# A change to a kernel

A Trainium2 kernel in Tile for eight cores. Each change is traced through the code before it is run; then its result is given, and at the end why.

## The inputs

From the reference program:

~~~python
D_MODEL = 1024
BATCH = 1
SEQ = 2048
DEPTH = 1
CONV_WIDTH = D_MODEL // 2
CONV_K = 3
RWKV_WIDTH = D_MODEL - CONV_WIDTH
HEAD_SIZE = 64
RWKV_HEADS = RWKV_WIDTH // HEAD_SIZE
D_DECAY_LORA = 64
D_AAA_LORA = 64
D_GATE_LORA = 128
D_FF = -(-8 * D_MODEL // (3 * 256)) * 256
N_MOD = 6
DEEPNORM_ALPHA = (2.0 * DEPTH) ** 0.25
DEEPNORM_BETA = (8.0 * DEPTH) ** -0.25
LN_EPS = 1e-5
GN_EPS = 64e-5
N_CONV_COLS = 3 * CONV_WIDTH
N_SHIFT_COLS = 3 * RWKV_WIDTH + D_DECAY_LORA + D_AAA_LORA + D_GATE_LORA
N_IN_COLS = N_CONV_COLS + N_SHIFT_COLS
kernel_name = "hymba_conv_rwkv7_deepnorm_adaln"
_drawn_inputs = setup_float32
def setup_float32(seed: int = 0) -> dict:
    key = jax.random.key(0)
    ks = jax.random.split(key, 24)
    def nrm(k, shape, scale):
        return jax.random.normal(k, shape, jnp.float32) * scale
    L, D = DEPTH, D_MODEL
    return {
        "x": nrm(ks[0], (BATCH, SEQ, D), 1.0),
        "c": nrm(ks[1], (BATCH, D), 1.0),
        "w_mod": nrm(ks[2], (L, D, N_MOD * D), 0.1 * D ** -0.5),
        "b_mod": nrm(ks[3], (L, N_MOD * D), 0.02),
        "w_in": nrm(ks[4], (L, D, N_IN_COLS), D ** -0.5),
        "conv_w": nrm(ks[5], (L, CONV_K, CONV_WIDTH), CONV_K ** -0.5),
        "mu_shift": jax.random.uniform(ks[6], (L, N_SHIFT_COLS), jnp.float32),
        "w0": jax.random.uniform(ks[7], (L, RWKV_WIDTH), jnp.float32, -5.0, -1.0),
        "w_decay_up": nrm(ks[8], (L, D_DECAY_LORA, RWKV_WIDTH), 0.1 * D_DECAY_LORA ** -0.5),
        "a0": nrm(ks[9], (L, RWKV_WIDTH), 0.1),
        "a_up": nrm(ks[10], (L, D_AAA_LORA, RWKV_WIDTH), 0.1 * D_AAA_LORA ** -0.5),
        "g_up": nrm(ks[11], (L, D_GATE_LORA, RWKV_WIDTH), D_GATE_LORA ** -0.5),
        "k_k": 0.85 + nrm(ks[12], (L, RWKV_WIDTH), 0.02),
        "k_a": 1.0 + nrm(ks[13], (L, RWKV_WIDTH), 0.02),
        "r_k": nrm(ks[14], (L, RWKV_HEADS, HEAD_SIZE), 0.1),
        "lnx_g": 1.0 + nrm(ks[15], (L, RWKV_WIDTH), 0.02),
        "lnx_b": nrm(ks[16], (L, RWKV_WIDTH), 0.02),
        "w_out": nrm(ks[17], (L, D, D), DEEPNORM_BETA * D ** -0.5),
        "ln1_g": 1.0 + nrm(ks[18], (L, D), 0.02),
        "ln1_b": nrm(ks[19], (L, D), 0.02),
        "w_ffn_in": nrm(ks[20], (L, D, 2 * D_FF), D ** -0.5),
        "w_ffn_out": nrm(ks[21], (L, D_FF, D), DEEPNORM_BETA * D_FF ** -0.5),
        "ln2_g": 1.0 + nrm(ks[22], (L, D), 0.02),
        "ln2_b": nrm(ks[23], (L, D), 0.02),
    }
def setup_float32(seed=0):
    import zlib
    import numpy as np
    out = dict(_drawn_inputs(seed))
    spreads = {}
    factors = {'w_decay_up': 8.0,
     'a0': 7.069,
     'a_up': 7.212,
     'k_k': 32.986,
     'k_a': 8.0,
     'lnx_g': 23.344,
     'lnx_b': 24.348,
     'ln1_g': 2.793,
     'ln1_b': 2.72,
     'ln2_g': 7.95,
     'ln2_b': 8.219}
    for name, (base, spread) in spreads.items():
        noise = np.random.default_rng([zlib.crc32(name.encode()), seed]).standard_normal(out[name].shape)
        drawn = base * np.exp(spread * noise) if base else spread * noise
        out[name] = __import__('jax').numpy.asarray(drawn.astype(out[name].dtype))
    for name, factor in factors.items():
        out[name] = (out[name] * factor).astype(out[name].dtype)
    return out
def setup_inputs():
    return {k: jnp.asarray(v).astype(jnp.bfloat16) for k, v in setup_float32(0).items()}
~~~

## The kernel

This version passes the check below. Parts that the changes do not touch are left out, as marked.

~~~python
from contextlib import contextmanager
import numpy as np
import ml_dtypes
import concourse.bass as bass
import concourse.tile as tile
from concourse import mybir
from concourse.kernels.custom_comms.mesh import tile_mesh_allgather_device
F = mybir.ActivationFunctionType
A = mybir.AluOpType
BF = mybir.dt.bfloat16
F32 = mybir.dt.float32
U8 = mybir.dt.uint8
X = mybir.AxisListType.X
RG = [list(range(8))]
NB = 2
P = 128
ALPHA = 2.0 ** 0.25
LN_EPS = 1e-5
GN_EPS = 64e-5
CDEC = float(np.exp(-0.5))
NFF = 22
MID = 64
def input_shard_spec():
    return {}
def _consts():
# ... lines 26 to 28 left out
    c["ident"] = np.eye(P, dtype=bf)
    lt = (p[:, None] < p[None, :]).astype(np.float32)
    le = (p[:, None] <= p[None, :]).astype(np.float32)
    c["mask4"] = np.concatenate([-lt, le, -lt, le], 1).astype(bf)
    c["sel"] = (p[:, None] // 64 == np.arange(2)[None, :]).astype(bf)
    blk = (p[:, None] // 64 == p[None, :] // 64).astype(np.float32)
    c["cen"] = (np.eye(P, dtype=np.float32) - blk / 64).astype(bf)
    hi = np.float32(ml_dtypes.bfloat16(ALPHA))
    c["alph"] = np.concatenate([np.eye(P) * hi, np.eye(P) * (ALPHA - hi)], 1).astype(bf)
    c["ip"] = (p[:, None] % 64 == np.arange(64)[None, :]).astype(bf)
    mx = np.zeros((P, 7, 64), np.uint8)
    mz = np.zeros((P, 7, 64), np.uint8)
# ... lines 41 to 50 left out
class _K:
    def __init__(self, tc, ins, outs):
        self.tc, self.nc, self.ins, self.out = tc, tc.nc, ins, outs[0]
        self.last = {}
        self.strict, self.pe = False, None
    def mm(self, key, ps, lhsT, rhs, start, stop, skip=False):
        nc, tc = self.nc, self.tc
        i = nc.tensor.matmul(ps, lhsT=lhsT, rhs=rhs, start=start, stop=stop, skip_group_check=skip)
        self._chain(key, i)
        return i
    def tr(self, key, ps, in_):
        n = in_.shape[0]
        i = self.nc.tensor.transpose(ps, in_, self.ident[0:n, 0:n])
        self._chain(key, i)
        return i
    def _chain(self, key, i):
        if self.strict and self.pe is not None:
            self.behind(i, self.pe, "program order")
        self.pe = i
        prev = self.last.get(id(key))
        if prev is not None and prev[0] is key:
            self.tc.add_manual_dep(
                i.ins, prev[1].ins.name,
                mybir.DependencyInfo(mybir.DependencyClass.NoSync, mybir.DependencyReason.DATA),
                reason="bank order")
        self.last[id(key)] = (key, i)
    def ps(self, tag="a", dt=F32):
        pool = {"a": self.psA, "f": self.psF, "t": self.psT}[tag]
        return pool.tile([P, 512 if dt == F32 else 1024], dt, name="ps_" + tag, tag=tag)
    def after(self, i, prev, why):
        self.tc.add_manual_dep(i.ins, prev.ins.name, mybir.DependencyInfo(mybir.DependencyClass.Sync, mybir.DependencyReason.DATA),
                               reason=why)
    def behind(self, i, prev, why):
        self.tc.add_manual_dep(i.ins, prev.ins.name, mybir.DependencyInfo(mybir.DependencyClass.NoSync, mybir.DependencyReason.DATA),
                               reason=why)
    @contextmanager
    def exchange(self, outs):
        with self.tc.collective(replica_groups=RG, shared_outs=[t[:] for t in outs], sems=len(outs)) as cc:
            n = 0
            def gather(src):
                nonlocal n
                inc = cc.remote_dma_broadcast_einops(outs[n][:], src, remote_sem=cc.sems[n], repeat="R p f -> S p R f")
                cc.wait_inc(cc.sems[n], inc, acquire=[outs[n][:]])
                n += 1
            yield gather
    def slot(self, shape):
        return self.s1.tile(shape, BF, name="slot", tag="slot", bufs=self.NS)
    def setup(self):
        nc, ins, s1 = self.nc, self.ins, self.s1
# ... lines 100 to 102 left out
        cst = s1.tile([P, sum(wid.values())], BF, name="cst")
# ... lines 104 to 111 left out
        wm1 = self.s2.tile([P, 8, 256], BF, name="wm1", tag="sc", bufs=2)
        pcr = s1.tile([10, P], BF, name="pcr")
        pcr2 = s1.tile([4, P], BF, name="pcr2")
        warm = s1.tile([P, 1], F32, name="warm")
# ... lines 116 to 121 left out
        xt = s1.tile([P, 2, 1024], BF, name="xt")
        self.x = [xt[:, 0, :], xt[:, 1, :]]
        nc.sync.dma_start(out=xt[:], in_=x[0, bass.ds(pid * 256, 256), :].rearrange("(b p) d -> p b d", p=P))
        xh = self.s2.tile([16, 1024], BF, name="xh", tag="bk", bufs=2)
# ... lines 126 to 129 left out
        wz = s1.tile([P, 256], BF, name="wz")
        nc.vector.memset(wz[:], 0.0)
        def warmup(n):
            wp = self.ps("f")
            for _ in range(n):
                self.mm(wp, wp[:, 0:256], wz[:, 0:P], wz[:], True, True)
# ... lines 136 to 144 left out
        def ldw(nm, t, off, c0, w):
            i = nc.sync.dma_start(out=t[:, :, off:off + w], in_=wi[:, :, c0:c0 + w])
            self.win[nm] = t[:, :, off:off + w]
            return i
        pr = s1.tile([66, P], BF, name="prow")
        rows = {}
        n = 0
        def prow(name, ap, nr, eng=nc.sync):
            nonlocal n
            eng.dma_start(out=pr[n:n + nr, :], in_=ap)
            rows[name] = n
            n += nr
# ... lines 157 to 170 left out
        pm = s1.tile([P, 14], F32, name="pmod")
        nc.vector.tensor_copy(out=pm[:, 0:10], in_=pt[:, 0:10])
        th = s1.tile([P, 8], F32, name="cth")
        nc.scalar.activation(out=th[:], in_=pm[:, 0:8], func=F.Tanh, scale=0.5)
        sg = s1.tile([P, 8], F32, name="csg")
        nc.vector.tensor_scalar(out=sg[:], in0=th[:], scalar1=0.5, scalar2=0.5, op0=A.mult, op1=A.add)
        sc = s1.tile([P, 8], BF, name="csilu")
        nc.vector.tensor_tensor(out=sc[:], in0=sg[:], in1=pm[:, 0:8], op=A.mult)
        def modgather(w, nq, b0, nm):
            mp = self.ps("a")
            for q in range(nq):
                for k in range(8):
                    self.mm(mp, mp[:, q:q + 1], w[:, k, q * P:(q + 1) * P], sc[:, k:k + 1], k == 0, k == 7)
            mloc = s1.tile([P, nq], F32, name="mloc" + nm)
            i = nc.vector.tensor_tensor(out=mloc[:], in0=mp[:, 0:nq], in1=pm[:, b0:b0 + nq], op=A.add)
            mall = self.mall[nm]
            self.gather(mloc[:])
            return mall[:].rearrange("p r f -> p (r f)"), i
        m1, mi = modgather(wm1, 2, 8, "1")
        warmup(14)
        def after(i):
            self.tc.add_manual_dep(i.ins, mi.ins.name, mybir.DependencyInfo(mybir.DependencyClass.Sync, mybir.DependencyReason.DATA),
                                   reason="bulk loads behind the modulation exchange")
        self.sh1 = m1[:, 0:8]
        sc1 = s1.tile([P, 8], F32, name="sc1")
# ... lines 196 to 199 left out
        self.waup = s1.tile([P, 512], BF, name="waup")
        self.gup = s1.tile([P, 512], BF, name="gup")
# ... lines 202 to 207 left out
        self.mx = s1.tile([P, 7, 64], U8, name="mx")
        self.mz = s1.tile([P, 7, 64], U8, name="mz")
# ... lines 210 to 217 left out
        for k, w in (("lnx_g", 512), ("lnx_b", 512), ("ln1_g", 1024), ("ln1_b", 1024)):
            t = s1.tile([P, w], BF, name="bc_" + k)
# ... lines 220 to 227 left out
        pc = s1.tile([P, nrow], F32, name="pcol")
        nc.vector.tensor_copy(out=pc[:], in_=pt[:, 0:nrow])
        self.col = lambda k, j=0, n=1: pc[:, rows[k] + j:rows[k] + j + n]
        ommu = s1.tile([P, 14], F32, name="ommu")
        nc.vector.tensor_scalar(out=ommu[:], in0=self.col("mu", 0, 14), scalar1=-1.0, scalar2=1.0, op0=A.mult, op1=A.add)
        self.ommu = ommu
        self.hb = s1.tile([P, 8], F32, name="hb")
        nc.vector.tensor_scalar(out=self.hb[:], in0=self.col("w0", 0, 8), scalar1=0.5, scalar2=None, op0=A.mult)
        self.ones = s1.tile([P, P], BF, name="ones")
        nc.vector.memset(self.ones[:], 1.0)
        self.m01 = s1.tile([P, 4, 129], BF, name="m01")
# ... lines 239 to 241 left out
    def rsqrt(self, out, in_, n):
        return self.nc.gpsimd.tensor_tensor(out=out, in0=in_, in1=self.mhalf[:, 0:n], op=A.pow)
    def affine_evac(self, out, in_, scale, bias, i):
        if i % 2 == 0:
            self.nc.scalar.activation(out=out, in_=in_, func=F.Identity, scale=scale, bias=bias)
        else:
            self.nc.vector.tensor_scalar(out=out, in0=in_, scalar1=scale, scalar2=bias, op0=A.mult, op1=A.add)
    def stage_x(self):
        nc = self.nc
        hT = self.s2.tile([P, 8, 258], BF, name="hT")
# ... lines 252 to 255 left out
        hh = self.s1.tile([P, 9, 8, 2], BF, name="haloT")
        nc.vector.memset(hh[:, 0, :, :], 0.0)
        sh = self.s1.tile([P, 8, 8, 2], F32, name="haloF")
# ... lines 259 to 271 left out
    def late_setup(self):
        nc, s1 = self.nc, self.s1
        mf = self.mf2
        self.gtb = []
        for gi, q0 in enumerate((0, 24)):
            t = s1.tile([P, 1024], BF, name=f"gtb{gi}")
            for h in range(2):
                dg = self.s2.tile([P, 4, P], BF, name="dg", bufs=2)
                for q in range(4):
                    nc.vector.tensor_scalar(out=dg[:, q, :], in0=self.ident, scalar1=mf[:, q0 + 4 * h + q:q0 + 4 * h + q + 1], scalar2=None, op0=A.mult)
                ps = self.ps("f")
                self.mm(ps, ps[:], self.ones[:], dg[:].rearrange("p a b -> p (a b)"), True, True)
# ... lines 284 to 286 left out
        a2 = s1.tile([P, 8], F32, name="a2")
        b2 = s1.tile([P, 8], F32, name="b2")
        t2 = s1.tile([P, 8], F32, name="t2")
# ... lines 290 to 298 left out
    def proj(self, key, ps_ap, w, c0, n, hT, t0, nt):
        for k in range(8):
            self.mm(key, ps_ap, w[:, k, c0:c0 + n], hT[:, k, t0:t0 + nt], k == 0, k == 7)
    def mixed(self, ci, out, ps, n=P):
        nc = self.nc
        t = self.s2.tile([P, 256], BF, name="mixt", tag="mixt", bufs=2)
        nc.scalar.activation(out=t[:], in_=ps[:, 1:257], func=F.Copy, scale=self.ommu[:, ci:ci + 1])
        nc.vector.scalar_tensor_tensor(out=out, in0=ps[:, 0:256], scalar=self.col("mu", ci), in1=t[:],
                                       op0=A.mult, op1=A.add)
    def stage_proj(self, g):
        s2 = self.s2
        S = self.st[g]
        for nm in "rkv":
            S[nm] = s2.tile([P, 4, P], BF, name=nm + "T", bufs=2)
        def one(w, c0, ci, out):
            ps = self.ps("a")
            self.proj(ps, ps[:, 0:257], self.win[w], c0, P, self.hT, 1, 257)
            self.mixed(ci, out, ps)
# ... lines 317 to 321 left out
        if g == 0:
            self.wa = self.s1.tile([P, 256], BF, name="wa")
            self.sg = self.s1.tile([P, 256], BF, name="sg")
            gl = s2.tile([P, 256], BF, name="gl")
            one("l", 0, 12, self.wa[:])
            self.wt = self.s1.tile([64, 256], BF, name="wt")
# ... lines 328 to 337 left out
    def stage_prep(self, b):
        nc, s2, cst = self.nc, self.s2, self.cst
        S = self.st[b]
        V = nc.vector
# ... lines 342 to 345 left out
        t1 = lambda nm, tag=None: s2.tile([P, 4, P], BF, name=nm, tag=tag or nm, bufs=2)
# ... lines 347 to 352 left out
        lw = s2.tile([P, 4, 129], F32, name="lw", tag="fa", bufs=2)
# ... lines 354 to 367 left out
        s8 = s2.tile([P, 8], F32, name="s8", bufs=2)
        V.tensor_scalar_max(out=s8[:], in0=ss[:, 0:8], scalar1=1e-24)
        r8 = s2.tile([P, 8], BF, name="r8", bufs=2)
        self.rsqrt(r8[:], s8[:], 8)
        yield
        L = s2.tile([P, 4, 129], F32, name="L", tag="fb", bufs=2)
        V.tensor_tensor_scan(out=fl(L), data0=fl(self.m01), data1=fl(lw), initial=0.0, op0=A.add, op1=A.add)
        for j in range(2):
            nc.scalar.activation(out=asg[:, 2 * j:2 * j + 2, :], in_=ap_[:, j * 256:(j + 1) * 256].rearrange("p (a b) -> p a b", a=2),
                                 func=F.Tanh, scale=0.5, bias=self.hb[:, 4 + 2 * b + j:5 + 2 * b + j])
        yield
        V.tensor_tensor(out=lw[:], in0=L[:], in1=L[:, :, MID:MID + 1].to_broadcast([P, 4, 129]), op=A.subtract)
        Ep = s2.tile([P, 4, 129], BF, name="Ep", bufs=2)
        En = s2.tile([P, 4, 129], BF, name="En", bufs=2)
        nc.scalar.activation(out=Ep[:], in_=lw[:], func=F.Exp, scale=-CDEC / 2)
        nc.scalar.activation(out=En[:], in_=lw[:], func=F.Exp, scale=CDEC / 2)
        rb = s2.tile([P, 512], BF, name="rb", tag="sq", bufs=2)
        V.tensor_copy(out=rb[:].rearrange("p (h c) -> p h c", h=8), in_=r8[:].unsqueeze(2).to_broadcast([P, 8, 64]))
        V.tensor_scalar(out=asg[:], in0=asg[:], scalar1=0.5, scalar2=0.5, op0=A.mult, op1=A.add)
        yield
        rp = self.ps("a")
        for j in range(4):
            self.mm(rp, rp[:, j * P:(j + 1) * P], rb[:, j * P:(j + 1) * P], self.ident, True, True)
        eM = s2.tile([P, 4], F32, name="eM", bufs=2)
        eE = s2.tile([P, 4], F32, name="eE", bufs=2)
        eC = s2.tile([P, 4], F32, name="eC", bufs=2)
        nc.scalar.activation(out=eE[:].unsqueeze(2), in_=lw[:, :, 128:129], func=F.Exp, scale=-CDEC / 2)
        nc.scalar.activation(out=eM[:].unsqueeze(2), in_=lw[:, :, 0:1], func=F.Exp, scale=CDEC / 2)
        nc.gpsimd.tensor_tensor(out=eC[:], in0=eE[:], in1=eM[:], op=A.mult)
        S["eM"], S["eC"] = eM, eC
        k2 = t1("k2")
        for j in range(2):
            V.tensor_scalar(out=k2[:, 2 * j:2 * j + 2, :], in0=asg[:, 2 * j:2 * j + 2, :], scalar1=self.col("ka", 2 * b + j),
                            scalar2=self.omka[:, 2 * b + j:2 * b + j + 1], op0=A.mult, op1=A.add)
        V.tensor_tensor(out=k2[:], in0=k2[:], in1=k[:], op=A.mult)
        yield
        AR = s2.tile([P, 4, 2, P], BF, name="AR", bufs=2)
        BT, KT, kkn = t1("BT"), t1("KT"), t1("kkn")
        V.tensor_tensor(out=KT[:], in0=k2[:], in1=En[:, :, 1:129], op=A.mult)
        for j in range(2):
            V.scalar_tensor_tensor(out=h2(kkn, j), in0=rp[:, j * 256:(j + 1) * 256].rearrange("p (a c) -> p a c", a=2),
                                   scalar=self.col("kk", 2 * b + j), in1=h2(k, j), op0=A.mult, op1=A.mult)
        V.tensor_tensor(out=BT[:], in0=kkn[:], in1=asg[:], op=A.mult)
        V.tensor_tensor(out=BT[:], in0=BT[:], in1=En[:, :, 1:129], op=A.mult)
        yield
        V.tensor_tensor(out=AR[:, :, 0, :], in0=kkn[:], in1=Ep[:, :, 0:128], op=A.mult)
        V.tensor_tensor(out=AR[:, :, 1, :], in0=r[:], in1=Ep[:, :, 1:129], op=A.mult)
        Be, Ke = t1("Be"), t1("Ke")
        nc.gpsimd.tensor_tensor(out=Ke[:], in0=KT[:], in1=bc(eE[:]), op=A.mult)
        nc.gpsimd.tensor_tensor(out=Be[:], in0=BT[:], in1=bc(eE[:]), op=A.mult)
        S.update(AR=AR, BT=BT, KT=KT, k2=k2, Be=Be, Ke=Ke)
        yield
    def stage_tok(self, b):
        nc, s2, cst = self.nc, self.s2, self.cst
        S = self.st[b]
        AR, Be, Ke = S["AR"], S["Be"], S["Ke"]
        pa = self.ps("t", BF)
        for j in range(4):
            self.tr(pa, pa[:, j * P:(j + 1) * P], S["v"][:, j, :])
        for j in range(4):
            self.tr(pa, pa[:, 512 + j * P:512 + (j + 1) * P], AR[:, j, 0, :])
        vt = s2.tile([P, 512], BF, name="vt", bufs=2)
        pc = self.ps("f")
        for j in range(4):
            self.mm(pc, pc[:, j * P:(j + 1) * P], S["v"][:, j, :], cst["cen"], True, True)
        vc = s2.tile([P, 512], BF, name="vc", bufs=2)
        nc.scalar.copy(out=vc[:], in_=pc[:])
        nc.scalar.copy(out=vt[:], in_=pa[:, 0:512])
        AM = s2.tile([P, 8, P], BF, name="AM", bufs=2)
        nc.scalar.activation(out=AM[:, :, 0:64], in_=pa[:, 512:1024].rearrange("p (h c) -> p h c", h=8), func=F.Copy, scale=-1.0)
        yield
        pb = self.ps("t", BF)
        for j in range(4):
            self.tr(pb, pb[:, j * P:(j + 1) * P], Be[:, j, :])
        for j in range(4):
            self.tr(pb, pb[:, 512 + j * P:512 + (j + 1) * P], Ke[:, j, :])
        bk = s2.tile([P, 1024], BF, name="bk", bufs=2)
        nc.scalar.copy(out=bk[:], in_=pb[:])
        dg = s2.tile([P, 2, 2, 64], F32, name="ghd", bufs=2)
        nc.gpsimd.tensor_tensor(out=dg[:], in0=self.cst["ip"].unsqueeze(1).unsqueeze(1).to_broadcast([P, 2, 2, 64]),
                                in1=S["eC"][:].rearrange("p (a q) -> p a q", q=2).unsqueeze(3).to_broadcast([P, 2, 2, 64]), op=A.mult)
        S["dg"] = dg
        rk = s2.tile([P, 4, P], BF, name="rkT", bufs=2)
        nc.gpsimd.tensor_tensor(out=rk[:], in0=S["r"][:], in1=S["k2"][:], op=A.mult)
        S.update(vt=vt, AM=AM, bk=bk, vc=vc, rk=rk)
        yield
    def stage_scores(self, b):
        nc, s2 = self.nc, self.s2
        S = self.st[b]
        sc = s2.tile([P, 8, 4, P], BF, name="sc", bufs=2)
        m4 = self.cst["mask4"]
        for h in range(8):
            j, o = h // 2, 64 * (h % 2)
            ps = self.ps("a")
            ar = S["AR"][o:o + 64, j, :, :].rearrange("p a b -> p (a b)")
            self.mm(ps, ps[:, 0:256], S["BT"][o:o + 64, j, :], ar, True, True)
            self.mm(ps, ps[:, 256:512], S["KT"][o:o + 64, j, :], ar, True, True)
            dst = sc[:, h, :, :].rearrange("p a t -> p (a t)")
            if h % 2 == 0:
                nc.vector.tensor_tensor(out=dst, in0=ps[:], in1=m4, op=A.mult)
            else:
                raw = s2.tile([P, 512], BF, name="scraw")
                nc.scalar.copy(out=raw[:], in_=ps[:])
                nc.vector.tensor_tensor(out=dst, in0=raw[:], in1=m4, op=A.mult)
            yield
        S["scA"], S["scR"] = sc[:, :, 0::2, :], sc[:, :, 1::2, :]
    def stage_m1(self, b):
        nc = self.nc
        S = self.st[b]
        mp = self.ps("f")
        for h in range(8):
            self.mm(mp, mp[:, h * 64:(h + 1) * 64], S["scA"][:, h, 1, :], S["vc"][:, h * 64:(h + 1) * 64], True, True)
        nc.scalar.copy(out=S["AM"][:, :, 64:128], in_=mp[:].rearrange("p (h c) -> p h c", h=8))
    def stage_inv(self, b):
        nc, s2 = self.nc, self.s2
        S = self.st[b]
        scA = S["scA"]
        xzu = s2.tile([P, 3, 8, P], BF, name="xzu", tag="xzu", bufs=2)
        Xt, Zt, Ut = xzu[:, 0, :, :], xzu[:, 1, :, :], xzu[:, 2, :, :]
        idb = self.ident.unsqueeze(1).to_broadcast([P, 8, P])
        nc.gpsimd.tensor_copy(out=Xt, in_=idb)
        nc.gpsimd.tensor_copy(out=Zt, in_=idb)
        nc.gpsimd.memset(Ut, 0.0)
        fl = lambda t: t.rearrange("p h c -> p (h c)")
        for l in range(7):
            m = 1 << l
            half = lambda ap, w: ap.rearrange("p (b two m) -> p b two m", two=2, m=m)[:, :, w, :]
            comp = lambda ap: ap.rearrange("p (b m) -> p b m", m=m)
            mask = lambda t: t[:, l, :].rearrange("p (b m) -> p b m", m=m).unsqueeze(1).to_broadcast([P, 8, 64 // m, m])
            half4 = lambda t, w: t.rearrange("p h (b two m) -> p h b two m", two=2, m=m)[:, :, :, w, :]
            comp4 = lambda ap: ap.rearrange("p (h b m) -> p h b m", h=8, m=m)
            up = self.ps("a")
            for h in range(8):
                self.mm(up, up[:, h * 64:(h + 1) * 64], scA[:, h, 0, :], half(Xt[:, h, :], 0), True, True)
            if l == 0:
                nc.vector.copy_predicated(out=half4(Zt, 1), mask=mask(self.mz), data=half4(scA[:, :, 0, :], 1))
                nc.vector.copy_predicated(out=half4(Xt, 0), mask=mask(self.mx), data=comp4(up[:]))
                yield
                continue
            nc.scalar.copy(out=half(fl(Ut), 0), in_=comp(up[:]))
            yield
            if l < 6:
                xp = self.ps("a")
                for h in range(8):
                    self.mm(xp, xp[:, h * 64:(h + 1) * 64], Zt[:, h, :], half(Ut[:, h, :], 0), True, True)
            zp = self.ps("a")
            for h in range(8):
                self.mm(zp, zp[:, h * 64:(h + 1) * 64], Ut[:, h, :], half(Zt[:, h, :], 1), True, True)
            if l < 6:
                nc.vector.copy_predicated(out=half4(Xt, 0), mask=mask(self.mx), data=comp4(xp[:]))
            if l < 5:
                nc.vector.copy_predicated(out=half4(Zt, 1), mask=mask(self.mz), data=comp4(zp[:]))
            else:
                z4 = zp[:].rearrange("p (h b m) -> p h b m", h=8, m=m)
                for blk in range(64 // m):
                    lo = blk * 2 * m
                    nc.scalar.copy(out=Zt[lo:lo + m, :, lo + m:lo + 2 * m], in_=z4[lo:lo + m, :, blk, :])
            yield
        S["Z"] = Zt
    def stage_comp(self, b):
        nc, s2 = self.nc, self.s2
        S = self.st[b]
        scA, scR, vt, bk, AM, Z = S["scA"], S["scR"], S["vc"], S["bk"], S["AM"], S["Z"]
        WU = s2.tile([P, 8, P], BF, name="WU", tag="fa", bufs=2)
        for g in range(2):
            wp = self.ps("a")
            for h in range(4):
                self.mm(wp, wp[:, h * P:(h + 1) * P], Z[:, g * 4 + h, :], AM[:, g * 4 + h, :], True, True)
            dst = WU[:, g * 4:g * 4 + 4, :].rearrange("p h c -> p (h c)")
            if g == 0:
                nc.scalar.copy(out=dst, in_=wp[:])
            else:
                nc.vector.tensor_copy(out=dst, in_=wp[:])
        S["WU"] = WU
        yield
        gp = self.ps("a")
        gx = self.ps("a")
        gh = s2.tile([P, 2, P], BF, name="gh", bufs=2)
        e2 = lambda t: t[:].rearrange("p (a q) -> p a q", q=2)
        bc = lambda ap: ap.unsqueeze(2).to_broadcast([P, 2, 64])
        for jl in range(2):
            for q in (1, 0):
                for hp in range(2):
                    jq = jl * 2 + q
                    h, o = jq * 2 + hp, 64 * hp
                    be, ke = bk[:, h * 64:(h + 1) * 64], bk[:, 512 + h * 64:512 + (h + 1) * 64]
                    w, u, v = WU[:, h, 0:64], WU[:, h, 64:128], vt[:, h * 64:(h + 1) * 64]
                    c = jq * P
                    if q == 1:
                        self.mm(gx, gx[o:o + 64, jl * P + 64:jl * P + 128], w, be, True, True)
                        self.mm(gp, gp[o:o + 64, c + 64:c + 128], be, u, True, True)
                    else:
                        self.mm(gx, gx[o:o + 64, jl * P:jl * P + 64], w, be, True, True)
                        self.mm(gp, gp[o:o + 64, c:c + 128], be, WU[:, h, :], True, True)
                    self.mm(gp, gp[o:o + 64, c + 64:c + 128], ke, v, False, True, True)
        gl = s2.tile([P, 2, 2, 64], BF, name="gloc", bufs=2)
        gx4 = gx[:, 0:256].rearrange("p (j q c) -> p j q c", j=2, q=2)
        t = s2.tile([P, 2, 2, 64], F32, name="ght")
        dg = S["dg"]
        b4 = lambda t_: t_[:].rearrange("p (a q) -> p a q", q=2).unsqueeze(3).to_broadcast([P, 2, 2, 64])
        nc.vector.tensor_tensor(out=t[:], in0=gx4, in1=b4(S["eM"]), op=A.mult)
        nc.vector.tensor_tensor(out=gl[:], in0=t[:], in1=dg[:], op=A.add)
        g0 = s2.tile([P, 2, P], BF, name="g0", bufs=2)
        gp4 = gp[:].rearrange("p (j q c) -> p j q c", j=2, q=2)
        nc.scalar.copy(out=g0[:], in_=gp4[:, :, 0, :])
        yield
        cx = self.ps("a")
        for jl in range(2):
            for hp in range(2):
                o = 64 * hp
                g1t = gl[o:o + 64, jl, 1, :]
                self.mm(cx, cx[o:o + 64, jl * P:jl * P + 64], g0[o:o + 64, jl, 0:64], g1t, True, True)
                self.mm(cx, cx[o:o + 64, jl * P + 64:jl * P + 128], g1t, g0[o:o + 64, jl, 64:128], True, True)
        h1 = s2.tile([P, 2, 64], F32, name="h1")
        nc.scalar.copy(out=h1[:], in_=gp4[:, :, 1, 64:128])
        cx3 = cx[:, 0:256].rearrange("p (j c) -> p j c", j=2)
        tt = s2.tile([P, 2, 64], F32, name="ght2")
        for jl in range(2):
            nc.vector.tensor_scalar(out=tt[:, jl, :], in0=cx3[:, jl, 0:64], scalar1=S["eM"][:, 2 * jl:2 * jl + 1], scalar2=None, op0=A.mult)
            nc.vector.scalar_tensor_tensor(out=gh[:, jl, 0:64], in0=gl[:, jl, 1, :], scalar=S["eC"][:, 2 * jl:2 * jl + 1], in1=tt[:, jl, :],
                                           op0=A.mult, op1=A.add)
        nc.vector.tensor_tensor(out=gh[:, :, 64:128], in0=cx3[:, :, 64:128], in1=h1[:], op=A.add)
        S["gl"], S["g0"] = gl, g0
        S["ghA"] = self.ghA[b]
        self.gather(gh[:].rearrange("p j c -> p (j c)"))
        yield
        qp = self.ps("a")
        for h in range(8):
            j, o = h // 2, 64 * (h % 2)
            self.mm(qp, qp[o:o + 64, j * P:(j + 1) * P], WU[:, h, 0:64], scR[:, h, 0, :], True, True)
        qT = s2.tile([P, 4, P], BF, name="qT", tag="sq", bufs=2)
        nc.vector.tensor_tensor(out=qT[:], in0=qp[:].rearrange("p (j c) -> p j c", j=4), in1=S["AR"][:, :, 1, :], op=A.add)
        S["qT"] = qT
        yield
    def stage_prefix(self, b):
        nc, s2 = self.nc, self.s2
        S = self.st[b]
        g4 = S["ghA"][:].rearrange("p r (j c) -> p r j c", j=2)
        SA = s2.tile([P, 8, 2, 64], BF, name=f"SA{b}", tag=f"SA{b}")
        nc.vector.memset(SA[:, 0, :, :], 0.0)
        self.got = nc.vector.tensor_copy(out=SA[:, 1, :, :], in_=g4[:, 0, :, 64:128])
        def step(dst, gt, s, h):
            ps = self.ps("a")
            for jl in range(2):
                for o in (0, 64):
                    self.mm(ps, ps[o:o + 64, jl * 64:(jl + 1) * 64], gt(jl, o), s[o:o + 64, jl, :], True, True)
            nc.vector.tensor_tensor(out=dst, in0=ps[:, 0:128].rearrange("p (j c) -> p j c", j=2), in1=h, op=A.add)
        for r in range(1, 7):
            step(SA[:, r + 1, :, :], lambda jl, o: g4[o:o + 64, r, jl, 0:64], SA[:, r, :, :], g4[:, r, :, 64:128])
            yield
        sq = s2.tile([P, 2, 2, 64], BF, name="sq2", bufs=2)
        nc.vector.tensor_copy(out=sq[:, 0, :, :].unsqueeze(1), in_=SA[:, bass.ds(self.pidv, 1), :, :])
        step(sq[:, 1, :, :], lambda jl, o: S["gl"][o:o + 64, jl, 0, :], sq[:, 0, :, :], S["g0"][:, :, 64:128])
        yield
        S0 = s2.tile([P, 4, P], BF, name="S0", tag="k2", bufs=2)
        nc.gpsimd.memset(S0[:], 0.0)
        em = S["eM"][:].rearrange("p (a q) -> p q a", q=2).unsqueeze(3)
        s4 = S0[:].rearrange("p (a q) c -> p q a c", q=2)
        for q in range(2):
            for o in (0, 64):
                nc.vector.tensor_tensor(out=s4[o:o + 64, q, :, o:o + 64], in0=sq[o:o + 64, q, :, :],
                                        in1=em[o:o + 64, q, :, :].to_broadcast([64, 2, 64]), op=A.mult)
        S["S0"] = S0
        yield
    def stage_conv(self):
        nc, s2 = self.nc, self.s2
        hT = self.hT
        yT = self.yT
        cwd = s2.tile([P, 12, P], BF, name="cwd", tag="SA0")
        nc.gpsimd.tensor_tensor(out=cwd[:], in0=self.ident.unsqueeze(1).to_broadcast([P, 12, P]),
                                in1=self.col("cw", 0, 12).unsqueeze(2).to_broadcast([P, 12, P]), op=A.mult)
        for j in range(4):
            c0 = j * P
            ev = {}
            for nm, t0, nt in (("cc", 0, 258), ("cu", 0, 258), ("cb", 2, 256)):
                ps = self.ps("f")
                self.proj(ps, ps[:, 0:nt], self.win[nm], c0, P, hT, t0, nt)
                e = s2.tile([P, 258], BF, name="e" + nm, bufs=2)
                nc.scalar.copy(out=e[:, 0:nt], in_=ps[:, 0:nt])
                ev[nm] = e
                yield
            z = s2.tile([P, 258], BF, name="z")
            nc.vector.tensor_tensor(out=z[:], in0=ev["cu"][:], in1=ev["cc"][:], op=A.mult)
            yield
            ps = self.ps("f")
            for i in range(3):
                self.mm(ps, ps[:, 0:256], cwd[:, 4 * i + j, :], z[:, i:i + 256], i == 0, i == 2)
            nc.vector.tensor_tensor(out=yT[:, j, :], in0=ps[:, 0:256], in1=ev["cb"][:, 0:256], op=A.mult)
            yield
    def stage_pre(self, b):
        nc, s2 = self.nc, self.s2
        S = self.st[b]
        vt = S["vt"]
        bp = self.ps("a")
        for j in range(4):
            self.mm(bp, bp[:, 2 * j:2 * j + 2], S["rk"][:, j, :], self.rkE[:, 2 * b + j // 2, :], True, True)
        gp = self.ps("a")
        gpq = gp[:].rearrange("p (a q c) -> p q a c", a=2, q=2)
        for q in range(2):
            self.mm(gp, gpq[:, q, :, :], self.sg[:, q * P:(q + 1) * P], self.gup[:, b * 256:(b + 1) * 256].rearrange("p (a c) -> p a c", a=2), True, True)
        q4 = lambda ap: ap.rearrange("p (a q c) -> p a q c", a=2, q=2)
        lnx = lambda k: self.bc[k][:, b * 256:(b + 1) * 256].rearrange("p (a c) -> p a c", a=2).unsqueeze(2).to_broadcast([P, 2, 2, P])
        h3 = lambda ap: ap.rearrange("p (h c) -> p h c", h=8)
        yield
        bon = s2.tile([P, 8], F32, name="bon", bufs=2)
        nc.vector.tensor_copy(out=bon[:], in_=bp[:, 0:8])
        ga = s2.tile([P, 512], BF, name="ga", tag="asg", bufs=2)
        nc.scalar.copy(out=ga[:], in_=gp[:])
        bv = s2.tile([P, 512], BF, name="bv", tag="kkn", bufs=2)
        nc.vector.tensor_tensor(out=h3(bv[:]), in0=h3(vt[:]), in1=bon[:].unsqueeze(2).to_broadcast([P, 8, 64]), op=A.mult)
        yield
        nc.vector.tensor_tensor(out=q4(bv[:]), in0=q4(bv[:]), in1=lnx("lnx_b"), op=A.add)
        nc.vector.tensor_tensor(out=bv[:], in0=bv[:], in1=ga[:], op=A.mult)
        yield
        nc.vector.tensor_tensor(out=q4(ga[:]), in0=q4(ga[:]), in1=lnx("lnx_g"), op=A.mult)
        S["bv"], S["ga"] = bv, ga
        yield
    def stage_post(self, b):
        nc, s2 = self.nc, self.s2
        V = nc.vector
        S = self.st[b]
        scR, vc, WU = S["scR"], S["vc"], S["WU"]
        yp = self.ps("a")
        for h in range(8):
            j = h // 2
            if h % 2 == 0:
                self.mm(yp, yp[:, j * P:(j + 1) * P], S["qT"][:, j, :], S["S0"][:, j, :], True, True)
            d = yp[:, h * 64:(h + 1) * 64]
            self.mm(yp, d, scR[:, h, 0, :], WU[:, h, 64:128], False, False, True)
            self.mm(yp, d, scR[:, h, 1, :], vc[:, h * 64:(h + 1) * 64], False, True, True)
        h3 = lambda ap: ap.rearrange("p (h c) -> p h c", h=8)
        ysq = s2.tile([P, 512], F32, name="ysq", tag="fb", bufs=2)
        nc.scalar.activation(out=ysq[:], in_=yp[:], func=F.Square)
        var = s2.tile([P, 8], F32, name="gvar", bufs=2)
        V.tensor_reduce(out=var[:], in_=h3(ysq[:]), axis=X, op=A.add)
        V.tensor_scalar(out=var[:], in0=var[:], scalar1=1.0 / 64, scalar2=GN_EPS, op0=A.mult, op1=A.add)
        self.rsqrt(var[:], var[:], 8)
        yn = s2.tile([P, 512], BF, name="yn", tag="Be", bufs=2)
        V.tensor_tensor(out=h3(yn[:]), in0=h3(yp[:]), in1=var[:].unsqueeze(2).to_broadcast([P, 8, 64]), op=A.mult)
        V.tensor_tensor(out=yn[:], in0=yn[:], in1=S["ga"][:], op=A.mult)
        V.tensor_tensor(out=yn[:], in0=yn[:], in1=S["bv"][:], op=A.add)
        pt = self.ps("t", BF)
        for j in range(4):
            self.tr(pt, pt[:, j * P:(j + 1) * P], yn[:, j * P:(j + 1) * P])
        nc.scalar.copy(out=self.yT[:, 4 + 2 * b:6 + 2 * b, :].rearrange("p a b -> p (a b)"), in_=pt[:, 0:512])
    def rstd(self, st, nm):
        V, s3 = self.nc.vector, self.s3
        mv = s3.tile([P, 2], F32, name="mv" + nm, bufs=2)
        V.bn_aggr(out=mv[:], in_=st[:].rearrange("p a b -> p (a b)"))
        rs = s3.tile([P, 2], F32, name="rs" + nm, bufs=2)
        V.tensor_scalar_add(out=rs[:, 0:1], in0=mv[:, 1:2], scalar1=LN_EPS)
        self.lastpow = self.rsqrt(rs[:, 0:1], rs[:, 0:1], 1)
        V.scalar_tensor_tensor(out=rs[:, 1:2], in0=mv[:, 0:1], scalar=-1.0, in1=rs[:, 0:1], op0=A.mult, op1=A.mult)
        return rs
    def wout_pre(self, b, tag):
        S = self.st[b]
        S["wp"] = []
        al = self.cst["alph"]
        for hh in range(2):
            ps = self.ps(tag)
            c = slice(hh * 512, (hh + 1) * 512)
            self.mm(ps, ps[:], al[:, 0:P], self.x[b][:, c], True, False)
            self.mm(ps, ps[:], al[:, P:2 * P], self.x[b][:, c], False, False)
            for k in range(4):
                self.mm(ps, ps[:], self.yT[:, k, b * P:(b + 1) * P], self.wout[:, k, c], False, False)
            S["wp"].append(ps)
    def stage_wout(self, b):
        nc, s3 = self.nc, self.s3
        V = nc.vector
        S = self.st[b]
        st = s3.tile([P, 2, 6], F32, name="st1", bufs=2)
        for hh in range(2):
            ps = S["wp"][hh]
            for k in range(4, 8):
                self.mm(ps, ps[:], self.yT[:, k, b * P:(b + 1) * P], self.wout[:, k, hh * 512:(hh + 1) * 512], False, k == 7)
            V.bn_stats(out=st[:, hh, :], in_=ps[:])
        rs = self.rstd(st, "1")
        xn = s3.tile([P, 1024], BF, name="xn", bufs=2)
# ... lines 746 to 754 left out
    def stage_x1(self, b):
        x1 = self.x[b]
        i = self.nc.gpsimd.tensor_tensor(out=x1, in0=self.st[b]["xn"][:], in1=self.bc["ln1_g"][:], op=A.mult)
        self.behind(i, self.lastpow, "statistics first")
        self.nc.gpsimd.tensor_tensor(out=x1, in0=x1, in1=self.bc["ln1_b"][:], op=A.add)
    def load_ffn(self):
        nc, ins = self.nc, self.ins
# ... lines 762 to 765 left out
        def tile_(shape):
            nonlocal n
            n += 1
            return self.slot(shape) if n <= 4 else self.s3.tile(shape, BF, name="wx", tag="wx", bufs=2)
# ... lines 770 to 783 left out
    def ffn_in(self, i, n, t0, nt):
# ... lines 785 to 792 left out
        sl = self.s3.tile([P, 256], BF, name="sl", bufs=2)
        nc.scalar.activation(out=sl[:], in_=ps[:, 0:256], func=F.Silu)
        nc.vector.tensor_tensor(out=self.ft[:, i:i + n, t0:t0 + nt], in0=ps[:, 256:512].rearrange("p (m t) -> p m t", m=n),
                                in1=sl[:].rearrange("p (m t) -> p m t", m=n), op=A.mult)
    def stage_ffn(self):
        nc, s3 = self.nc, self.s3
        V = nc.vector
        for i in range(12, NFF):
            self.ffn_in(i, 1, 0, 256)
        oa = [s3.tile([P, 8, 1024], BF, name=f"oa{b}") for b in range(NB)]
        with self.exchange(oa) as gather:
            for b in range(NB):
                u = s3.tile([P, 1024], F32, name="u", bufs=2)
                st = s3.tile([P, 2, 6], F32, name="st2", bufs=2)
                for hh in range(2):
                    ps = self.ps("a")
                    c = slice(hh * 512, (hh + 1) * 512)
                    for k in range(NFF):
                        self.mm(ps, ps[:], self.ft[:, k, b * P:(b + 1) * P], self.wo[k // 8][:, k % 8, c], k == 0, k == NFF - 1)
                    V.tensor_tensor(out=u[:, c], in0=ps[:], in1=self.gtb[1][:, c], op=A.mult)
                    V.scalar_tensor_tensor(out=u[:, c], in0=self.x[b][:, c], scalar=ALPHA, in1=u[:, c], op0=A.mult, op1=A.add)
                    V.bn_stats(out=st[:, hh, :], in_=u[:, c])
                rs = self.rstd(st, "2")
                xo = s3.tile([P, 1024], BF, name="xo", bufs=2)
                nc.scalar.activation(out=xo[:, 0:512], in_=u[:, 0:512], func=F.Identity, scale=rs[:, 0:1], bias=rs[:, 1:2])
                V.tensor_scalar(out=xo[:, 512:1024], in0=u[:, 512:1024], scalar1=rs[:, 0:1], scalar2=rs[:, 1:2], op0=A.mult, op1=A.add)
                for hh in (1, 0):
                    c = slice(hh * 512, (hh + 1) * 512)
                    V.tensor_tensor(out=xo[:, c], in0=xo[:, c], in1=self.bc["ln2_g"][:, c], op=A.mult)
                    V.tensor_tensor(out=xo[:, c], in0=xo[:, c], in1=self.bc["ln2_b"][:, c], op=A.add)
                gather(xo[:])
                dst = self.out[0, :, :].rearrange("(r b p) d -> p b r d", b=2, p=P)[:, b, :, :]
                nc.sync.dma_start(out=dst[:, 0:4, :], in_=oa[b][:, 0:4, :])
                nc.scalar.dma_start(out=dst[:, 4:8, :], in_=oa[b][:, 4:8, :])
    def go(self):
        nc, tc = self.nc, self.tc
        self.NS = 4
        self.st = [dict() for _ in range(NB)]
        with tc.sbuf_pool(name="s1", bufs=1) as self.s1, \
                tc.psum_pool(name="psA", bufs=4) as self.psA, tc.psum_pool(name="psF", bufs=2) as self.psF, \
                tc.psum_pool(name="psT", bufs=2) as self.psT:
            self.pidv = nc.vector.partition_id()
            with tc.sbuf_pool(name="s2", bufs=1) as self.s2:
                self.mixer()
            with tc.sbuf_pool(name="s3", bufs=1) as self.s3:
                self.h2 = self.s3.tile([P, 8, 256], BF, name="h2")
                self.load_ffn()
                for k in ("ln2_g", "ln2_b"):
                    self.bc[k] = self.s3.tile([P, 1024], BF, name="bc_" + k)
                    nc.sync.dma_start(out=self.bc[k][:], in_=self.ins[k][0, :].partition_broadcast(P))
                self.ft = self.s3.tile([P, NFF, 256], BF, name="ft")
                self.stage_wout(0)
                for i in range(0, 12, 2):
                    self.ffn_in(i, 2, 0, P)
                self.wout_pre(1, "a")
                self.stage_wout(1)
                self.stage_x1(0)
                self.stage_x1(1)
                for i in range(0, 12, 2):
                    self.ffn_in(i, 2, P, P)
                self.stage_ffn()
    def mixer(self):
        nc, s1 = self.nc, self.s1
        self.mall = {"1": s1.tile([P, 8, 2], F32, name="mall1"), "2": s1.tile([P, 8, 4], F32, name="mall2")}
        with self.exchange(list(self.mall.values())) as self.gather:
            self.front()
        self.back()
    def front(self):
        nc, s1 = self.nc, self.s1
        self.setup()
        self.cb = {}
        self.mhalf = s1.tile([P, 8], F32, name="mhalf")
        nc.vector.memset(self.mhalf[:], -0.5)
        for v in (1.0,):
            t = s1.tile([P, 1], F32, name=f"cb{int(v * 1e6)}")
            nc.vector.memset(t[:], v)
            self.cb[v] = t
        self.omka = s1.tile([P, 4], F32, name="omka")
        nc.vector.tensor_scalar(out=self.omka[:], in0=self.col("ka", 0, 4), scalar1=-1.0, scalar2=1.0, op0=A.mult, op1=A.add)
        self.rkE = s1.tile([P, 4, 2], BF, name="rkE")
        nc.vector.tensor_tensor(out=self.rkE[:], in0=self.cst["sel"].unsqueeze(1).to_broadcast([P, 4, 2]),
                                in1=self.col("rk", 0, 4).unsqueeze(2).to_broadcast([P, 4, 2]), op=A.mult)
        self.yT = s1.tile([P, 8, 256], BF, name="yT")
        self.stage_x()
        run = lambda *gs: [None for g in gs for _ in g]
        def zipped(*gs):
            gs = list(gs)
            while gs:
                gs = [g for g in gs if next(g, gs) is not gs]
        P0, P1 = self.stage_proj(0), self.stage_proj(1)
        R0, R1 = self.stage_prep(0), self.stage_prep(1)
        for _ in range(4):
            next(P0)
        next(R0)
        zipped(P0, R0)
        zipped(P1, R0)
        self.conv = self.stage_conv()
        next(self.conv)
        sc0, sc1 = self.stage_scores(0), self.stage_scores(1)
        T0, T1 = self.stage_tok(0), self.stage_tok(1)
        def some(g, n):
            for i in range(1000):
                if i % n == n - 1 and next(g, g) is g:
                    return
                yield
        zipped(sc0, R1, T0)
        self.mf2 = self.modgather2()
        self.run, self.zipped, self.sc1g, self.T1 = run, zipped, sc1, T1
    def back(self):
        run, zipped, sc1, T1 = self.run, self.zipped, self.sc1g, self.T1
        conv = self.conv
        self.stage_m1(0)
        inv0, inv1 = self.stage_inv(0), self.stage_inv(1)
        self.strict = True
        late = self.late_setup()
        for _ in range(4):
            next(inv0)
            next(sc1)
            next(T1, None)
            next(conv)
            next(sc1)
            next(late)
        run(sc1, T1)
        self.stage_m1(1)
        for n in range(9):
            next(inv0, None)
            next(inv1, None)
            if n < 4:
                next(late, None)
            next(conv, None)
            next(conv, None)
        run(inv0)
        C0, C1 = self.stage_comp(0), self.stage_comp(1)
        self.ghA = [self.s2.tile([P, 8, 256], BF, name=f"ghA{b}") for b in range(2)]
        with self.exchange(self.ghA) as self.gather:
            zipped(inv1, C0)
            zipped(C1, conv)
            self.strict = False
        run(late)
        F0, F1 = self.stage_prefix(0), self.stage_prefix(1)
        zipped(F0, self.stage_pre(0), self.stage_pre(1))
        run(F1)
        self.wout_pre(0, "f")
        self.stage_post(0)
        self.stage_post(1)
def kernel(tc, ins, outs):
    _K(tc, ins, outs).go()
~~~

## The check

Each version is built for the chip and then run in the instruction-level simulator with its race detector on. The run must end, and the outputs must be finite and agree with the reference within bounds. A version can fail by a data race, a semaphore race, a deadlock, NaN or inf, wrong values, a read of memory that it has not written, or a refusal by the build. The simulator fills memory that was never written with NaN and refuses most reads of bytes that still belong to an earlier tile. Tile gives a tile its slot at its first write; tiles of one tag take their slots in the order in which the code first writes them, while other ready work may be reordered; a deadlock over slots is found when the kernel is built. The race detector takes semaphore waits and drains, with what follows from them, as order. Queue order serves between TensorE's matmuls and transposes, except in the row-tile case below; on another engine it does not order a compute instruction's write after an earlier compute instruction's read, whatever the distance. It also counts as data races, when nothing orders them, two engines on one PSUM bank and 32-partition quadrant, reads included; two matmuls from different row tiles of one tiling mode into one bank and quadrant; and two Pool instructions in which different Q7 cores both read or both write the same 16 partitions, the cores being counted from each operand's start partition. A wait on an engine's compute instruction covers its earlier compute instructions. Most reads of SBUF or PSUM bytes last written under another tensor's name are refused, padding included.

## Change 1, to the kernel above

~~~diff
--- before.py
+++ after.py
@@ -466,7 +466,7 @@
             if h % 2 == 0:
                 nc.vector.tensor_tensor(out=dst, in0=ps[:], in1=m4, op=A.mult)
             else:
-                raw = s2.tile([P, 512], BF, name="scraw")
+                raw = s2.tile([P, 512], BF, name="scraw", tag="ght")
                 nc.scalar.copy(out=raw[:], in_=ps[:])
                 nc.vector.tensor_tensor(out=dst, in0=raw[:], in1=m4, op=A.mult)
             yield
@@ -633,7 +633,7 @@
         nc, s2 = self.nc, self.s2
         hT = self.hT
         yT = self.yT
-        cwd = s2.tile([P, 12, P], BF, name="cwd", tag="SA0")
+        cwd = s2.tile([P, 12, P], BF, name="cwd")
         nc.gpsimd.tensor_tensor(out=cwd[:], in0=self.ident.unsqueeze(1).to_broadcast([P, 12, P]),
                                 in1=self.col("cw", 0, 12).unsqueeze(2).to_broadcast([P, 12, P]), op=A.mult)
         for j in range(4):
@@ -891,11 +891,11 @@
         sc0, sc1 = self.stage_scores(0), self.stage_scores(1)
         T0, T1 = self.stage_tok(0), self.stage_tok(1)
         def some(g, n):
-            for i in range(1000):
+            for i in range(4 * n):
                 if i % n == n - 1 and next(g, g) is g:
                     return
                 yield
-        zipped(sc0, R1, T0)
+        zipped(sc0, R1, T0, some(self.conv, 2))
         self.mf2 = self.modgather2()
         self.run, self.zipped, self.sc1g, self.T1 = run, zipped, sc1, T1
     def back(self):
@@ -919,18 +919,22 @@
             next(inv1, None)
             if n < 4:
                 next(late, None)
-            next(conv, None)
-            next(conv, None)
+            if n % 2 == 0:
+                next(conv, None)
         run(inv0)
         C0, C1 = self.stage_comp(0), self.stage_comp(1)
         self.ghA = [self.s2.tile([P, 8, 256], BF, name=f"ghA{b}") for b in range(2)]
         with self.exchange(self.ghA) as self.gather:
             zipped(inv1, C0)
-            zipped(C1, conv)
-            self.strict = False
+            next(C1)
+            next(conv, None)
+            next(C1)
+            next(conv, None)
+            run(C1)
         run(late)
         F0, F1 = self.stage_prefix(0), self.stage_prefix(1)
-        zipped(F0, self.stage_pre(0), self.stage_pre(1))
+        zipped(F0, self.stage_pre(0), conv, self.stage_pre(1))
+        self.strict = False
         run(F1)
         self.wout_pre(0, "f")
         self.stage_post(0)
~~~

### Trace

1. The hunks in order.
 - stage_scores: `raw` gets `tag="ght"`, pool s2.
 - stage_conv: `cwd` loses `tag="SA0"` and has its own slot.
 - front: `some` runs `4 * n` rounds, and `some(self.conv, 2)` joins `zipped(sc0, R1, T0, ...)`.
 - back, nine-trip loop: one `next(conv, None)` on even n instead of two per trip.
 - back, exchange: `zipped(C1, conv)` becomes C1, conv, C1, conv, `run(C1)`.
 - back, prefix: conv joins `zipped(F0, ..)`, and `strict = False` moves behind that call.

2. Do `raw` and the tile named "ght" collide? `raw` is 512 BF elements, 1024 bytes. The "ght" tile is `[P, 2, 2, 64]` F32, 256 × 4 = 1024 bytes, and the pool has `bufs=1`. `raw` is written by `nc.scalar.copy` for h = 1, 3, 5, 7 of sc0, then of sc1, and each is read by one vector multiply in the same step. The other user is `t` in stage_comp, written from `gx4` and read into `gl`. sc0 ends in front, `run(sc1, T1)` comes before `stage_comp` is created, so the write order on the tag is eight `raw`, then `t` of C0, then `t` of C1. Each reuse waits for one vector reader that needs nothing later. No cycle, and each tile is written whole before its read under its own name.

3. Is `cwd` still valid throughout conv? It is 12 × 128 × 2 = 3072 bytes, written once by Pool before the first yield, and is the sole printed user of its new name. SA0 `[P,8,2,64]` BF is 2048 bytes and now owns its tag. With the old tag, `SA[:, 0, :, :]` in stage_prefix would have had to wait for conv's last matmul, which now runs alongside the prefix; the own slot removes that. Space: SA0 3072 becomes 2048 + 3072, while scraw's 1024 goes; the net growth is about 1024 bytes per partition. The tiles of setup, stage_x and stage_prep are partly left out, so no total can be formed.

4. Are all conv steps run before yT is read? Conv has five yields per j, 20 in all. The single `next(self.conv)` in front makes 1. `some` with n = 2 runs i = 0..7 and steps at 1, 3, 5, 7, making 5; `zipped` keeps going until `some` ends, so none is lost, and `some` is a generator whose yielded None differs from the sentinel. The four-trip loop makes 9. Even n of range(9) are 0, 2, 4, 6, 8, making 14. Two inside the exchange make 16, the "cc" step of j = 3. Four yields and the end remain for the prefix `zipped`, which runs each generator to its end. So `yT[:, 3, :]` is written before `wout_pre(0, "f")` reads k = 0..3 in code order, and Tile then adds the dependence.

5. Do the earlier conv steps in front read anything not ready? They read `hT`, `self.win["cc"]`, `["cu"]`, `["cb"]` and `cwd`. `hT` comes from stage_x, already read by stage_proj. The loads are issued by `ldw` calls in setup, partly left out; setup runs at the head of front, and a printed conv step was already in front. No printed line between there and back fills `win`. The verdict does not rest on more.

6. Does the "f" tag (2 banks) stall in front? T0's `pc` is written and copied out by ScalarE in the same step. Each conv step writes one "f" bank and reads it in the same step: `nc.scalar.copy` for the projections, a vector multiply for the last. Neither reader needs a later "f" tile. The `e` tags have two buffers: the j = 1 `ecc` takes the second, the j = 2 one waits for z of j = 0, which is earlier in code. `z` has one buffer and waits for the previous j's three matmuls, also earlier.

7. Does extending `strict` close a cycle with the "a" tag (4 banks)? Round 1 of the prefix writes in code order: F0's `ps` (a), `bp`, `gp` of pre0 (a), the conv "cu" bank (f), `bp`, `gp` of pre1 (a). That is five "a" tiles. The fifth waits for F0's vector add, earlier in code. In round 2 F0 comes first and its sixth "a" tile needs a bank whose reader may lie later in code: `bon` reads `bp` of pre0 in pre0's second step. That copy needs only the `bp` matmuls, ahead of F0's in PE order, and a "bon" slot, of which there are two. So VectorE can run it before that PE instruction is issued. After round 2 all four pre banks have been read by `bon` and `ga`, and later F0 steps use banks read earlier.

8. Can conv's own waits block PE against that chain? In rounds 2 to 4 conv projects "cb", forms z, then does three matmuls behind z. z reads `ecu` and `ecc`, both copied by ScalarE from earlier matmuls. `ga` on ScalarE takes the "asg" slot, whose users ended in stage_prep. No conv reader waits for a later PE instruction. F0's matmuls wait for the second exchange; each core's `gh` is sent inside C0 and C1, before any prefix matmul, so no core waits for a peer that waits for it.

9. Is anything unordered by PSUM bank or row tile? Conv's matmuls use all 128 rows and a bank of their own from psF. F0's pairs use rows and output partitions o = 0 and 64, so their quadrants differ. Successive tiles in a bank are separated by the release after their readers. The Trainium skill's PSUM page has two engines on one bank and quadrant collide even at different columns; here each conv bank has TensorE, then one reader, with a dependence between.

10. Does the NoSync chain across the exit of the exchange matter? The first F0 matmul now goes behind a C1 matmul made inside the `with`; both are on PE in the same direction as code order. The earlier version already chained into that block from outside. `self.strict` is False again before `run(F1)` and `wout_pre`, whose two held "f" banks come after conv's last.

11. Does C1 keep its order? Steps 1 and 2 run by hand, `run(C1)` does `cx`, the gather and `qT`. C0 finished in `zipped(inv1, C0)`, so gathers occur as b = 0 then 1, matching `outs[n]` and `cc.sems[n]`.

12. Weighing: no certain fault was met. The riskiest new access is F0's sixth "a" bank under strict PE order; the line `nc.vector.tensor_copy(out=bon[:], in_=bp[:, 0:8])`, which needs only earlier matmuls, closes it. The residue is about 1 KiB more SBUF with an unformable total. The forecast is a pass.

Verdict before the run: it passes the check (chance of passing: 82 in 100).

### Result

The version passed the check.

## Why change 1 passed

A near version deadlocked:

~~~text
concourse.bass_interp.DeadlockException: Deadlock detected!
Tile SA0_1534 (needed by I-1535, InstMemset from kernel.py::607) is waiting for a slot of tag 'SA0' (without tag= or offset=, a tile's tag is its name) of pool 's2' (bufs=1); all of that tag's slots are held by cwd_550.
Tile slot_1799 (needed by I-1800, InstDMACopy from kernel.py::775) is waiting for a slot of tag 'slot' (without tag= or offset=, a tile's tag is its name) of pool 's1' (bufs=4); all of that tag's slots are held by slot_147, slot_148, slot_1796, slot_236.
If the tiles on a line above must be live at the same time, raise bufs= for their tag or give some of them another tag.
[cut]
~~~

From that version to this one:

~~~diff
--- before.py
+++ after.py
@@ -467,5 +467,5 @@
                 nc.vector.tensor_tensor(out=dst, in0=ps[:], in1=m4, op=A.mult)
             else:
-                raw = s2.tile([P, 512], BF, name="scraw")
+                raw = s2.tile([P, 512], BF, name="scraw", tag="ght")
                 nc.scalar.copy(out=raw[:], in_=ps[:])
                 nc.vector.tensor_tensor(out=dst, in0=raw[:], in1=m4, op=A.mult)
@@ -634,5 +634,5 @@
         hT = self.hT
         yT = self.yT
-        cwd = s2.tile([P, 12, P], BF, name="cwd", tag="SA0")
+        cwd = s2.tile([P, 12, P], BF, name="cwd")
         nc.gpsimd.tensor_tensor(out=cwd[:], in0=self.ident.unsqueeze(1).to_broadcast([P, 12, P]),
                                 in1=self.col("cw", 0, 12).unsqueeze(2).to_broadcast([P, 12, P]), op=A.mult)
~~~

The place most likely to break was the `SA0` slot. Conv now runs on beside the prefix: `zipped(F0, self.stage_pre(0), conv, self.stage_pre(1))`. F0's first step comes first in that call and does `nc.vector.memset(SA[:, 0, :, :], 0.0)` into the tile tagged `SA0` in a pool with `bufs=1`. Conv still has to read `cwd` in `cwd[:, 4 * i + j, :]` for j = 3, and those matmuls are written after F0's first matmuls. With `self.strict` true, `_chain` puts every matmul behind the previous one.

In the near version `cwd` carried `tag="SA0"`. Its message says `SA0_1534`, needed by an `InstMemset`, waits while the slot is held by `cwd_550`. The printed code closes the cycle: the memset waits for conv's last matmuls, those stand behind F0's matmuls in PE order, and F0's matmuls read the `SA` tile. The `slot` line is likely a consequence.

`cwd = s2.tile([P, 12, P], BF, name="cwd")` gives `cwd` its own slot and removes that wait. In the earlier passing kernel the shared tag was safe because `zipped(C1, conv)` finished conv before the prefix was created. Tagging `raw` with `ght` frees the 1024 bytes of `scraw`, likely to help pay for the new slot. The deciding rule, one tile per slot until its last reader, comes from the message and the code.

On a chip. No chip run of this version is shown, and a pass in the simulator leaves that open.

The trace in hindsight. Step 3 decided it: it named the old tag's wait on conv's last matmul and the own slot that removes it, though step 12 called the "a" banks the riskiest access instead. Its count holds: 2048 + 3072 replaces 3072, less 1024, a net 1024 bytes. Step 4's counts of 5, 9, 14 and 16 of 20 yields recount correctly. Step 9 holds in "F0's pairs use rows and output partitions o = 0 and 64, so their quadrants differ": the line `self.mm(ps, ps[o:o + 64, jl * 64:(jl + 1) * 64], gt(jl, o), s[o:o + 64, jl, :], True, True)` bears it out. Step 6 is false in one detail, "Each conv step writes one "f" bank": the step that forms `z` writes none, and its conclusion still stands. Steps 3 and 5 rested partly on left-out lines; the pass settles the space and the loads of `win` for this build.

To carry over. When a generator is moved to run beside a later stage under a forced PE order, check whether any tile it still reads shares a one-buffer tag with a tile that stage writes first.
